# A change to a kernel

A Trainium2 kernel in Tile for eight cores. Each change is traced through the code before it is run; then its result is given, and at the end why.

## The inputs

From the reference program:

~~~python
D_MODEL = 2048
BATCH = 1
SEQ = 256
DEPTH = 2
CHUNK = 64
N_META = 16
N_A_LAYERS = DEPTH // 2
N_B_LAYERS = DEPTH - N_A_LAYERS
SSD_EXPAND = 2
SSD_D_INNER = SSD_EXPAND * D_MODEL
SSD_HEADDIM = 64
SSD_HEADS = SSD_D_INNER // SSD_HEADDIM
SSD_GROUPS = 8
SSD_HEADS_PER_GROUP = SSD_HEADS // SSD_GROUPS
SSD_STATE = 128
SSD_CONV = 4
SSD_CONV_DIM = SSD_D_INNER + 2 * SSD_GROUPS * SSD_STATE
SSD_IN_DIM = SSD_D_INNER + SSD_CONV_DIM + SSD_HEADS
SB_HEAD_DIM = 128
SB_HEADS = D_MODEL // SB_HEAD_DIM
SB_WIDTH = SB_HEADS * SB_HEAD_DIM
Q_BLOCK = 128
FFN_HIDDEN = -(-8 * D_MODEL // (3 * 256)) * 256
EPS = 1e-6
kernel_name = "yoco_ssd_stickbreaking_hybrid"
_drawn_inputs = setup_float32
def setup_float32(seed: int = 0) -> dict:
    key = jax.random.key(0)
    ks = jax.random.split(key, 24)
    f32 = jnp.float32
    def nrm(k, shape, scale):
        return jax.random.normal(k, shape, f32) * scale
    x = nrm(ks[0], (BATCH, SEQ, D_MODEL), 1.0)
    meta_tokens = nrm(ks[1], (N_META, D_MODEL), 1.0)
    norm_mix = 1.0 + nrm(ks[2], (DEPTH, D_MODEL), 0.02)
    norm_ffn = 1.0 + nrm(ks[3], (DEPTH, D_MODEL), 0.02)
    ssd_in_proj = nrm(ks[4], (N_A_LAYERS, D_MODEL, SSD_IN_DIM), D_MODEL ** -0.5)
    ssd_conv_w = nrm(ks[5], (N_A_LAYERS, SSD_CONV, SSD_CONV_DIM), SSD_CONV ** -0.5)
    ssd_conv_b = nrm(ks[6], (N_A_LAYERS, SSD_CONV_DIM), 0.02)
    dt0 = jnp.exp(jax.random.uniform(ks[7], (N_A_LAYERS, SSD_HEADS), f32,
                                     math.log(1e-3), math.log(1e-1)))
    ssd_dt_bias = dt0 + jnp.log(-jnp.expm1(-dt0))
    ssd_a_log = jnp.log(jax.random.uniform(ks[8], (N_A_LAYERS, SSD_HEADS), f32, 1.0, 16.0))
    ssd_d = 1.0 + nrm(ks[9], (N_A_LAYERS, SSD_HEADS), 0.02)
    ssd_norm = 1.0 + nrm(ks[10], (N_A_LAYERS, SSD_D_INNER), 0.02)
    ssd_out_proj = nrm(ks[11], (N_A_LAYERS, SSD_D_INNER, D_MODEL), SSD_D_INNER ** -0.5)
    kv_norm = 1.0 + nrm(ks[12], (D_MODEL,), 0.02)
    w_kv = nrm(ks[13], (D_MODEL, 2 * SB_WIDTH), D_MODEL ** -0.5)
    sb_w_q = nrm(ks[14], (N_B_LAYERS, D_MODEL, SB_WIDTH), D_MODEL ** -0.5)
    sb_w_o = nrm(ks[15], (N_B_LAYERS, SB_WIDTH, D_MODEL), SB_WIDTH ** -0.5)
    ffn_gate_up = nrm(ks[16], (DEPTH, D_MODEL, 2 * FFN_HIDDEN), D_MODEL ** -0.5)
    ffn_down = nrm(ks[17], (DEPTH, FFN_HIDDEN, D_MODEL), FFN_HIDDEN ** -0.5)
    final_norm = 1.0 + nrm(ks[18], (D_MODEL,), 0.02)
    return {"x": x, "meta_tokens": meta_tokens, "norm_mix": norm_mix, "norm_ffn": norm_ffn,
            "ssd_in_proj": ssd_in_proj, "ssd_conv_w": ssd_conv_w, "ssd_conv_b": ssd_conv_b,
            "ssd_dt_bias": ssd_dt_bias, "ssd_a_log": ssd_a_log, "ssd_d": ssd_d,
            "ssd_norm": ssd_norm, "ssd_out_proj": ssd_out_proj, "kv_norm": kv_norm,
            "w_kv": w_kv, "sb_w_q": sb_w_q, "sb_w_o": sb_w_o, "ffn_gate_up": ffn_gate_up,
            "ffn_down": ffn_down, "final_norm": final_norm}
def setup_float32(seed=0):
    import zlib
    import numpy as np
    out = dict(_drawn_inputs(seed))
    spreads = {}
    factors = {'norm_ffn': 3.654,
     'ssd_d': 4.469,
     'ssd_norm': 3.376,
     'kv_norm': 19.421,
     'final_norm': 8.083}
    for name, (base, spread) in spreads.items():
        noise = np.random.default_rng([zlib.crc32(name.encode()), seed]).standard_normal(out[name].shape)
        drawn = base * np.exp(spread * noise) if base else spread * noise
        out[name] = __import__('jax').numpy.asarray(drawn.astype(out[name].dtype))
    for name, factor in factors.items():
        out[name] = (out[name] * factor).astype(out[name].dtype)
    return out
def setup_inputs():
    return {k: jnp.asarray(v).astype(jnp.bfloat16) for k, v in setup_float32(0).items()}
~~~

## The kernel

This version passes the check below. Parts that the changes do not touch are left out, as marked.

~~~python
from contextlib import ExitStack
import ml_dtypes
import numpy as np
import concourse.bass as bass
from concourse import mybir
BF = mybir.dt.bfloat16
FH = mybir.dt.float16
F32 = mybir.dt.float32
AF = mybir.ActivationFunctionType
ALU = mybir.AluOpType
AX = ("core_a", "core_b", "hbm")
GROUPS = [list(range(8))]
EPS = 1e-6
L = 272
HALVES = ((0, 144), (144, 128))
CHUNKS = ((0, 16), (16, 128), (144, 128))
def input_shard_spec():
    return {
# ... lines 19 to 25 left out
        "sb_w_q": (None, None, AX),
        "sb_w_o": (None, None, AX),
# ... lines 28 to 35 left out
        (r > c),
        -(r >= c).astype(np.float32),
        (r < c),
        np.where(r >= c, -1e30, 0.0),
        np.full((128, 128), 1.0 / 2048.0),
        np.full((128, 128), -1.0),
        np.full((128, 128), 1.0),
    ]
    return np.concatenate([np.asarray(m, np.float32) for m in mats], axis=1).astype(
        ml_dtypes.bfloat16
    )
# ... lines 47 to 53 stand in the diff
    wp = es.enter_context(tc.sbuf_pool(name="wp", bufs=1))
    cp = es.enter_context(tc.sbuf_pool(name="cp", bufs=1))
    ap_ = es.enter_context(tc.sbuf_pool(name="act", bufs=1))
    pm = es.enter_context(tc.psum_pool(name="pm", bufs=4))
    pq = es.enter_context(tc.psum_pool(name="pq", bufs=4))
    early = ExitStack()
    tp = early.enter_context(tc.sbuf_pool(name="early", bufs=1))
    def acc():
        return pm.tile([128, 512], F32, name="ps_mm", tag="mm")
    def sm():
# ... lines 64 to 69 stand in the diff
    def dep(later, earlier):
        tc.add_manual_dep(
            later.ins, earlier.ins.name,
            mybir.DependencyInfo(mybir.DependencyClass.Sync, mybir.DependencyReason.DATA),
            reason="weight pacing",
        )
    hist = []
    def wload(dst, src, pace=3):
        d = SP.dma_start(out=dst, in_=src)
        if pace and len(hist) >= pace:
            dep(d, hist[-pace])
        hist.append(d)
    def send(items, stream=0):
        with tc.collective(
            replica_groups=GROUPS, shared_outs=[d for d, _, _ in items], sems=len(items)
        ) as cc:
            incs = []
            for k, (d, s_, dims) in enumerate(items):
                f, r = dims.split(" ", 1)
                pat = f"R {dims} -> S {f} R {r}" if f != "1" else f"R p {r} -> S (R p) {r}"
# ... lines 90 to 102 stand in the diff
    idh = cp.tile([128, 128], FH, name="idh")
    V.tensor_copy(idh[:], cst[:, 0, :])
    IDN, TRI, U, NL, SU, NEG, MEAN, NONE, ONES = (cst[:, i, :] for i in range(9))
    stk = cp.tile([80, 128], BF, name="stk")
    def rows(ap):
        return ap.rearrange("(a p) -> a p", p=128)
    cw, cb = ins["ssd_conv_w"], ins["ssd_conv_b"]
    S.dma_start(out=stk[0:16, :], in_=rows(ins["norm_mix"][0, :]))
    for k in range(4):
        P.dma_start(out=stk[24 + 4 * k : 28 + 4 * k, :], in_=rows(cw[0, k, bass.ds(gpid * 512, 512)]))
    P.dma_start(out=stk[40:44, :], in_=cw[0, :, bass.ds(gpid * 128 + 4096, 128)])
    P.dma_start(out=stk[44:48, :], in_=cw[0, :, bass.ds(gpid * 128 + 5120, 128)])
    S.dma_start(out=stk[16:20, :], in_=ins["norm_ffn"][:, :].rearrange("l (a p) -> (l a) p", p=128))
    S.dma_start(out=stk[20:24, :], in_=rows(ins["ssd_norm"][0, :]))
    S.dma_start(out=stk[48:64, :], in_=rows(ins["kv_norm"][:]))
    S.dma_start(out=stk[64:80, :], in_=rows(ins["norm_mix"][1, :]))
    dtb = cp.tile([128, 8], BF, name="dtb")
    alog = cp.tile([128, 8], BF, name="alog")
    dsk = cp.tile([128, 4], BF, name="dsk")
    S.dma_start(out=dtb[:], in_=ins["ssd_dt_bias"][0:1, :].to_broadcast([128, 8]))
    S.dma_start(out=alog[:], in_=ins["ssd_a_log"][0:1, :].to_broadcast([128, 8]))
    cbr = cp.tile([1, 6, 128], BF, name="cbr")
    P.dma_start(
        out=cbr[:, 0:4, :], in_=cb[0:1, bass.ds(gpid * 512, 512)].rearrange("o (a p) -> o a p", p=128)
    )
    P.dma_start(out=cbr[:, 4, :], in_=cb[0:1, bass.ds(gpid * 128 + 4096, 128)])
    P.dma_start(out=cbr[:, 5, :], in_=cb[0:1, bass.ds(gpid * 128 + 5120, 128)])
    dv = ins["ssd_d"][0:1, :].rearrange("o (i h) -> o h i", h=2)
    with nc.allow_non_contiguous_dma(reason="8 head scalars"):
        P.dma_start(out=dsk[0:64, :], in_=dv[:, 0, :].to_broadcast([64, 4]))
        P.dma_start(out=dsk[64:128, :], in_=dv[:, 1, :].to_broadcast([64, 4]))
    xo = tp.tile([128, 2, 256], BF, name="xo", tag="xe")
    xom = tp.tile([16, 256], BF, name="xom")
    P.dma_start(
        out=xo[:], in_=ins["x"][0, :, bass.ds(gpid * 256, 256)].rearrange("(t p) c -> p t c", p=128)
    )
    P.dma_start(out=xom[:], in_=ins["meta_tokens"][:, bass.ds(gpid * 256, 256)])
    gfin = cp.tile([128, 256], BF, name="gfin")
    P.dma_start(out=gfin[:], in_=ins["final_norm"][:].unsqueeze(0).to_broadcast([128, 256]))
    ip = ins["ssd_in_proj"][0].rearrange("(k p) c -> p k c", p=128)
    w_bc = wp.tile([128, 16, 264], BF, name="w_bc", tag="wbc")
    w_x = wp.tile([128, 16, 512], BF, name="w_x", tag="wx")
    w_z = wp.tile([128, 16, 512], BF, name="w_z", tag="wz")
    SP.dma_start(out=w_bc[:, :, 256:264], in_=ip[:, :, bass.ds(pid * 8 + 10240, 8)])
    for q in range(4):
        ks = slice(4 * q, 4 * q + 4)
        wload(w_x[:, ks, :], ip[:, ks, bass.ds(pid * 512 + 4096, 512)], 0)
    for q in range(2):
        ks = slice(8 * q, 8 * q + 8)
        wload(w_bc[:, ks, 0:128], ip[:, ks, bass.ds(pid * 128 + 8192, 128)], 0)
    for q in range(2):
        ks = slice(8 * q, 8 * q + 8)
        wload(w_bc[:, ks, 128:256], ip[:, ks, bass.ds(pid * 128 + 9216, 128)], 0)
    for q in range(4):
        ks = slice(4 * q, 4 * q + 4)
        wload(w_z[:, ks, :], ip[:, ks, bass.ds(pid * 512, 512)], 0)
    w_out = wp.tile([128, 8, 4, 256], BF, name="w_out")
    wo_ = ins["ssd_out_proj"][0].rearrange("(r i p) c -> p r i c", i=4, p=128)
# ... lines 161 to 178 stand in the diff
        for i in range(5):
            wload(w[:, :, i, :], src[i * 128 : i * 128 + 128])
        wload(w[0:64, :, 5, :], src[640:704])
        return w
    idf = cp.tile([128, 128], F32, name="idf")
    V.tensor_copy(idf[:], IDN)
    onef = cp.tile([8, 128], F32, name="onef")
    V.memset(onef[:], 1.0 / 2048.0)
    onr = cp.tile([1, 144], FH, name="onr")
    V.memset(onr[:], 1.0)
    gv = cp.tile([128, 80], F32, name="gv")
    gssd = cp.tile([128, 4], F32, name="gssd")
    dgd = tp.tile([128, 4, 128], BF, name="dgd")
    dskf = cp.tile([128, 4], F32, name="dskf")
    aneg = cp.tile([128, 8], F32, name="aneg")
    pre = tp.tile([128, 6, L + 3], FH, name="pre")
# ... lines 195 to 225 stand in the diff
            for a in range(2):
                kt = 2 * k2 + a
                cs = slice(kt * 128, kt * 128 + 128)
                o = a * n
                if h == 0:
                    T.transpose(pt[:, o : o + 16], xnm[:, cs], idh[0:16, 0:16])
                    T.transpose(pt[:, o + 16 : o + 144], xn[:, 0, cs], idh[:])
                else:
                    T.transpose(pt[:, o : o + 128], xn[:, 1, cs], idh[:])
            for a in range(2):
                kt = 2 * k2 + a
                o = a * n
                if a:
# ... lines 239 to 245 stand in the diff
    dab = cp.tile([128, 3, 8], F32, name="dab")
    S.activation(aneg[:], alog[:], AF.Exp)
    V.tensor_scalar(aneg[:], aneg[:], -1.0, None, op0=ALU.mult)
    pd = sm()
    for j, (h, t0) in enumerate(((0, 0), (0, 16), (1, 0))):
        for kt in range(16):
            T.matmul(
                pd[:, 8 * j : 8 * j + 8], uT[h][:, kt, t0 : t0 + 128], w_bc[:, kt, 256:264],
                start=(kt == 0), stop=(kt == 15),
            )
    def b3(ap):
        return ap.unsqueeze(1).to_broadcast([128, 3, 8])
    V.tensor_tensor(dtv[:], pd[:, 0:24].rearrange("p (j h) -> p j h", h=8), b3(dtb[:]), op=ALU.add)
    S.activation(dab[:], dtv[:], AF.Abs)
    S.activation(dab[:], dab[:], AF.Exp, scale=-1.0)
    S.activation(dab[:], dab[:], AF.Ln, bias=1.0)
    V.scalar_tensor_tensor(dtv[:], dtv[:], 0.0, dab[:], op0=ALU.max, op1=ALU.add)
    V.tensor_scalar(dt8[:], dtv[:], 0.125, None, op0=ALU.mult)
    V.tensor_tensor(dA[:], dtv[:], b3(aneg[:]), op=ALU.mult)
    dgc = tp.tile([128, 4, 6, 128], BF, name="dgc", tag="dgc")
    for i in (0, 1, 2, 3, 4, 5):
# ... lines 267 to 288 stand in the diff
        if j > 0:
            pe = sm()
            for i in range(4):
                T.matmul(
                    pe[:, i * n : i * n + n], daxf[0:n, i * 128 : i * 128 + 128], TRI[0:n, 0:n],
                    start=True, stop=True,
                )
            e1[j] = tp.tile([128, 4, n], FH, name=f"e1{j}")
            S.activation(e1[j][:], pe[:, 0 : 4 * n].rearrange("p (i q) -> p i q", q=n), AF.Exp)
        if j < 2:
            p2 = sm()
            T.matmul(p2[0:n, 0:8], U[0:n, 0:n], dA[0:n, j, :], start=True, stop=True)
            e2[j] = tp.tile([128, 8], F32, name=f"e2{j}")
            S.activation(e2[j][0:n, :], p2[0:n, 0:8], AF.Exp)
        dec[j] = tp.tile([128, 8, n], FH, name=f"dec{j}")
        for hh in range(2):
            pseg = sm()
            hs = slice(4 * hh, 4 * hh + 4)
            pv = pseg[0:n, 0 : 4 * n].rearrange("p (h q) -> p h q", q=n)
            T.matmul(pv, U[0:n, 0:n], vv[j][0:n, hs, :], start=True, stop=True)
            S.activation(dec[j][0:n, hs, :], pv, AF.Exp)
        if j == 1:
            nonlocal el
            pl = sm()
            T.matmul(pl[:, 0:512], ONES[0:n, :], daxf[0:n, :], start=True, stop=True)
            el = tp.tile([128, 512], FH, name="el")
            S.activation(el[:], pl[:, 0:512], AF.Exp)
    act = [tp.tile([128, 6, n], FH, name=f"act{h}") for h, (t0, n) in enumerate(HALVES)]
    zg = [tp.tile([128, 4, n], FH, name=f"zg{h}") for h, (t0, n) in enumerate(HALVES)]
    def in_tile(i, h):
        t0, n = HALVES[h]
        ps = acc()
        for kt in range(16):
            w = (
                w_x[:, kt, i * 128 : i * 128 + 128]
                if i < 4
                else w_bc[:, kt, (i - 4) * 128 : (i - 4) * 128 + 128]
            )
            T.matmul(ps[:, 0:n], w, uT[h][:, kt, :], start=(kt == 0), stop=(kt == 15))
        if i % 2:
            S.copy(pre[:, i, 3 + t0 : 3 + t0 + n], ps[:, 0:n])
        else:
            V.tensor_copy(pre[:, i, 3 + t0 : 3 + t0 + n], ps[:, 0:n])
    def silu2(dst, src, n):
        th = tp.tile([128, 144], F32, name="th", bufs=2)
        S.activation(th[:, 0:n], src, AF.Tanh, scale=0.5)
        V.scalar_tensor_tensor(dst, th[:, 0:n], 1.0, src, op0=ALU.add, op1=ALU.mult)
    def conv(i, h):
        t0, n = HALVES[h]
        pc = sm()
        T.matmul(pc[:, 0:n], cbr[:, i, :], onr[:, 0:n], start=True, stop=False)
        for k in range(4):
            T.matmul(
                pc[:, 0:n], dgc[:, k, i, :], pre[:, i, t0 + k : t0 + k + n], start=False, stop=(k == 3)
            )
        silu2(act[h][:, i, :], pc[:, 0:n], n)
    def z_tile(i, h):
        t0, n = HALVES[h]
        ps = acc()
        for kt in range(16):
            T.matmul(
                ps[:, 0:n], w_z[:, kt, i * 128 : i * 128 + 128], uT[h][:, kt, :],
                start=(kt == 0), stop=(kt == 15),
            )
        silu2(zg[h][:, i, :], ps[:, 0:n], n)
    mine_g = [ap_.tile([128, 4, n], FH, name=f"mg{h}") for h, (t0, n) in enumerate(HALVES)]
    recv_g = [ap_.tile([128, 8, 4, n], FH, name=f"rg{h}", tag=f"rg{h}") for h, (t0, n) in enumerate(HALVES)]
    xd, bt, Sst, gt = {}, {}, {}, {}
    for h in range(2):
        gt[h] = tp.tile([128, 4, HALVES[h][1]], F32, name=f"gt{h}")
    def ssd_in(j):
        t0, n = CHUNKS[j]
        h = 0 if j < 2 else 1
        sl = slice(t0 - HALVES[h][0], t0 - HALVES[h][0] + n)
        px = pq.tile([128, 1024], FH, name="px", tag="sm")
        for i in range(4):
            T.transpose(px[0:n, i * 128 : i * 128 + 128], act[h][:, i, sl], idh[:])
        if j < 2:
# ... lines 367 to 375 stand in the diff
        )
        V.tensor_tensor(
            dec[j][0:n], dec[j][0:n],
            cbm[0:n, 0:n].unsqueeze(1).to_broadcast([n, 8, n]), op=ALU.mult,
        )
        if j < 2:
            bt[j] = tp.tile([128, 128], FH, name=f"bt{j}")
            S.copy(bt[j][0:n, :], px[0:n, 512:640])
    def ssd_y(j):
        t0, n = CHUNKS[j]
        h = 0 if j < 2 else 1
        sl = slice(t0 - HALVES[h][0], t0 - HALVES[h][0] + n)
        py = acc()
        for i in range(4):
            T.matmul(
                py[:, i * n : i * n + n], dgd[:, i, :], act[h][:, i, sl],
                start=(i == 0), stop=False, skip_group_check=True,
            )
        if j > 0:
            pof = sm()
            for i in range(4):
                T.matmul(
                    pof[:, i * n : i * n + n], Sst[j - 1][:, i * 128 : i * 128 + 128], act[h][:, 5, sl],
                    start=True, stop=True,
                )
        for hd in range(8):
            po = (hd % 2) * 64
            T.matmul(
                py[po : po + 64, (hd // 2) * n : (hd // 2) * n + n], xd[j][0:n, hd, :], dec[j][0:n, hd, :],
                start=False, stop=True, skip_group_check=True,
            )
# ... lines 407 to 415 stand in the diff
        t0, n = CHUNKS[j]
        xe = tp.tile([128, 8, 64], FH, name="xe", tag="xe", bufs=1)
        P.tensor_tensor(xe[0:n], xd[j][0:n], bc_heads(e2[j][0:n, :], n, 64), op=ALU.mult)
        ps = sm()
        T.matmul(ps[:, 0:512], bt[j][0:n, :], xe[0:n].rearrange("p h d -> p (h d)"), start=True, stop=True)
        Sst[j] = tp.tile([128, 512], FH, name=f"Sst{j}")
        if j == 0:
            V.tensor_copy(Sst[j][:], ps[:, 0:512])
        else:
            P.tensor_tensor(el[:], el[:], Sst[0][:], op=ALU.mult)
# ... lines 426 to 444 stand in the diff
        cs = slice(a * 128, a * 128 + 128)
        T.transpose(pt[:, 0:16], xom[:, cs], IDN[0:16, 0:16])
# ... lines 447 to 459 stand in the diff
    for i in (1, 2, 3, 4):
        conv(i, 0)
    in_tile(0, 1)
    conv(5, 0)
    in_tile(1, 1)
    ssd_in(0)
    ssd_in(1)
# ... lines 467 to 499 stand in the diff
            if g is None:
                V.tensor_copy(mh[:, a, :], hout[:, a, :])
            else:
                V.tensor_scalar(mh[:, a, :], hout[:, a, :], gv[:, g + a : g + a + 1], None, op0=ALU.mult)
# ... lines 504 to 536 stand in the diff
            self.wm = wp.tile([128, 16, 2, 64], BF, name=f"w_mix{layer}", tag="wbc")
            self.r3 = [ap_.tile([128, 8, 3, n], FH, name=f"r3{layer}{h}", tag=f"rg{h}") for h, n in enumerate(ns)]
            self.r2 = [ap_.tile([128, 8, 2, n], FH, name=f"r2{layer}{h}", tag=f"r2{h}") for h, n in enumerate(ns)]
            self.r1 = [ap_.tile([64, 8, n], FH, name=f"r1{layer}{h}", tag=f"r1{h}") for h, n in enumerate(ns)]
            self.m3 = [lt.tile([128, 3, n], FH, name="m3", tag=f"m3{h}", bufs=1) for h, n in enumerate(ns)]
            self.m2 = [lt.tile([128, 2, n], FH, name="m2", tag=f"m2{h}", bufs=1) for h, n in enumerate(ns)]
# ... lines 543 to 549 stand in the diff
                self.R = row_scale(self.rs[hf], n)
            R = self.R
            ps = acc()
            if i == 5:
                for kt in range(16):
                    T.matmul(
                        ps[:, 0:n], self.wm[:, kt].rearrange("p s c -> p (s c)"),
                        self.rh[hf][:, kt // 2, kt % 2, :], start=(kt == 0), stop=(kt == 15),
                    )
# ... lines 559 to 565 stand in the diff
                            ps[:, s_ * n : s_ * n + n], w[:, kt, s_, c : c + 128],
                            self.rh[hf][:, kt // 2, kt % 2, :], start=(kt == 0), stop=(kt == 15),
                        )
                g_, u_, m, R1, R2 = ps[:, 0:n], ps[:, n : 2 * n], 128, R[:], R[:]
                dst = self.m3[hf][:, i, :] if i < 3 else self.m2[hf][:, i - 3, :]
            gr = lt.tile([128, 144], F32, name="gr")
            ur = lt.tile([128, 144], F32, name="ur")
            th = lt.tile([128, 144], F32, name="thf")
            V.tensor_tensor(gr[0:m, 0:n], g_, R1, op=ALU.mult)
            S.activation(th[0:m, 0:n], gr[0:m, 0:n], AF.Tanh, scale=0.5)
            V.tensor_tensor(ur[0:m, 0:n], u_, R2, op=ALU.mult)
            V.scalar_tensor_tensor(gr[0:m, 0:n], th[0:m, 0:n], 1.0, gr[0:m, 0:n], op0=ALU.add, op1=ALU.mult)
            V.tensor_tensor(dst, gr[0:m, 0:n], ur[0:m, 0:n], op=ALU.mult)
# ... lines 579 to 591 left out
    h1 = cp.tile([128, 2, L], F32, name="h1", tag="ho")
    rh1, rs1 = stream_tiles("h1", (144, 128), 1)
    def out_proj(hf):
        t0, n = HALVES[hf]
        p2 = []
        for a in range(2):
            ps = acc()
            for r in range(8):
                for i in range(4):
                    T.matmul(
                        ps[:, 0:n], w_out[:, r, i, a * 128 : a * 128 + 128], recv_g[hf][:, r, i, :],
                        start=(r == 0 and i == 0), stop=(r == 7 and i == 3),
                    )
            p2.append(ps[:, 0:n])
# ... lines 606 to 619 stand in the diff
    h2 = cp.tile([128, 2, L], F32, name="h2", tag="he")
    rh2, rs2 = stream_tiles("h2", (144, 128), 2)
    def down0(hf):
        t0, n = HALVES[hf]
        ps = acc()
        ks = list(f0.kpairs(hf))
        for kk, (r, i, m, src) in enumerate(ks):
            for a in range(2):
                T.matmul(
                    ps[:, a * n : a * n + n], w_dn0[0:m, r, i, a * 128 : a * 128 + 128], src,
                    start=(kk == 0 and a == 0), stop=(kk == len(ks) - 1), skip_group_check=True,
                )
        sl = slice(t0, t0 + n)
# ... lines 633 to 658 stand in the diff
            hs = slice(hd * 128, hd * 128 + 128)
            ps = acc()
            for kt in range(16):
                T.matmul(
                    ps[:, 0:n], w_kv[:, kt, 0, hs].bitcast(FH), rh2[hf][:, kt // 2, kt % 2, :],
                    start=(kt == 0), stop=(kt == 15),
                )
            V.tensor_tensor(kT[:, hd, sl], ps[:, 0:n], R[:], op=ALU.mult)
        for hd in range(2):
            hs = slice(hd * 128, hd * 128 + 128)
            ps = acc()
            for kt in range(16):
                T.matmul(
                    ps[:, 0:128], w_qo[:, 0, kt, hs].bitcast(FH),
                    rh2[hf][:, kt // 2, kt % 2, q0 : q0 + 128], start=(kt == 0), stop=(kt == 15),
                )
            V.scalar_tensor_tensor(
                qT[:, hd, hf * 128 : hf * 128 + 128], ps[:, 0:128], 128.0**-0.5, R[:, q0 : q0 + 128],
                op0=ALU.mult, op1=ALU.mult,
            )
        for hd in range(2):
            hs = slice(hd * 128, hd * 128 + 128)
            ps = acc()
            for kt in range(16):
                T.matmul(
                    ps[:, 0:n], w_kv[:, kt, 1, hs].bitcast(FH), rh2[hf][:, kt // 2, kt % 2, :],
                    start=(kt == 0), stop=(kt == 15),
                )
            V.tensor_tensor(vT[:, hd, sl], ps[:, 0:n], R[:], op=ALU.mult)
    def v_tok(hf):
        for j in ((0, 1), (2,))[hf]:
            t0, n = CHUNKS[j]
            pv = pq.tile([128, 1024], FH, name="pv", tag="sm")
            for hd in range(2):
                T.transpose(pv[0:n, hd * 128 : hd * 128 + 128], vT[:, hd, t0 : t0 + n], idh[:])
            V.tensor_copy(vt[0:n, j, :], pv[0:n, 0:256])
    mine_o = [ap_.tile([128, 2, 128], FH, name=f"mo{h}") for h in range(2)]
    recv_o = [ap_.tile([128, 8, 2, 128], FH, name=f"ro{h}", tag=f"rg{h}") for h in range(2)]
    sp, att = {}, {}
    def att_z(hf):
        qs = slice(hf * 128, hf * 128 + 128)
        ab = {}
        pz = {}
        tiles = list(range(hf + 2))
        for j in tiles:
            t0, n = CHUNKS[j]
            pz[j] = sm()
            for hd in range(2):
                T.matmul(
                    pz[j][0:n, hd * 128 : hd * 128 + 128], kT[:, hd, t0 : t0 + n], qT[:, hd, qs],
# ... lines 709 to 714 left out
            s_ = lt.tile([128, 2, 128], FH, name="spt", tag=f"sp{j}{hf}", bufs=1)
# ... lines 716 to 724 left out
    def att_e(hf):
        qs = slice(hf * 128, hf * 128 + 128)
        tiles = list(range(hf + 2))
        for j in reversed(tiles):
            t0, n = CHUNKS[j]
            pE = sm()
            for hd in range(2):
                o_ = pE[0:n, hd * 128 : hd * 128 + 128]
                last = j == tiles[-1]
                T.matmul(o_, kT[:, hd, t0 : t0 + n], qT[:, hd, qs], start=True, stop=False)
                for j2 in tiles[j + 1 :]:
                    m = CHUNKS[j2][1]
                    T.matmul(o_, NONE[0:m, 0:n], sp[hf, j2][0:m, hd, :], start=False, stop=False)
                T.matmul(o_, NL[0:n, 0:n], sp[hf, j][0:n, hd, :], start=False, stop=not last)
                if last:
                    T.matmul(o_, IDN[0:n, 0:n], NEG[0:n, 0:128], start=False, stop=True)
            a_ = lt.tile([128, 2, 128], FH, name="att", tag=f"att{j}", bufs=1)
            S.activation(a_[0:n].rearrange("p h q -> p (h q)"), pE[0:n, 0:256], AF.Exp)
            att[j] = a_
    def att_o(hf):
        tiles = list(range(hf + 2))
        po = acc()
        for hd in range(2):
            for j in reversed(tiles):
                n = CHUNKS[j][1]
# ... lines 750 to 755 left out
    h3 = cp.tile([128, 2, 256], F32, name="h3", tag="ho")
    rh3, rs3 = stream_tiles("h3", (128, 128), 1)
    def w_o(hf):
        p2 = []
        for a in range(2):
            ps = acc()
            for kt in range(16):
                T.matmul(
                    ps[:, 0:128], w_qo[:, 1, kt, a * 128 : a * 128 + 128], recv_o[hf][:, kt // 2, kt % 2, :],
                    start=(kt == 0), stop=(kt == 15),
                )
            p2.append(ps[:, 0:128])
# ... lines 768 to 772 left out
    att_z(0)
    v_tok(0)
    down0(1)
    w_dn1 = load_dn(1)
    att_e(0)
    att_o(0)
    kvq(1)
    att_z(1)
    v_tok(1)
    w_o(0)
# ... lines 783 to 795 stand in the diff
    h3t = cp.tile([128, 2, 256], F32, name="h3t", tag="he")
    for t in range(2):
        pt = sm()
        for a in range(2):
            T.transpose(pt[:, a * 128 : a * 128 + 128], h3[:, a, t * 128 : t * 128 + 128], idf[:])
        S.copy(h3t[:, t, :], pt[:, 0:256])
    recv_f = [ap_.tile([128, 8, 129], F32, name=f"rf{h}", tag=f"h0{h}") for h in range(2)]
    def down1(hf):
        ps = acc()
        ks = list(f1.kpairs(hf))
        for kk, (r, i, m, src) in enumerate(ks):
            T.matmul(ps[:, 0:256], src, w_dn1[0:m, r, i, :], start=(kk == 0), stop=(kk == len(ks) - 1))
        h4 = lt.tile([128, 256], F32, name="h4", bufs=1)
        V.scalar_tensor_tensor(h4[:], ps[:, 0:256], 0.5, h3t[:, hf, :], op0=ALU.mult, op1=ALU.add)
        mf = ap_.tile([128, 129], F32, name=f"mf{hf}")
        jk = lt.tile([128, 256], BF, name="jk", bufs=1)
        S.activation(jk[:], h4[:], AF.Square, accum_out=mf[:, 128:129])
        V.tensor_tensor(mf[:, 0:128].bitcast(BF), h4[:], gfin[:], op=ALU.mult)
        send([(recv_f[hf][:], mf[:], "p c")])
    def final(hf):
        st = lt.tile([128, 1], F32, name="st")
        V.tensor_reduce(
            st[:], recv_f[hf][:, :, 128:129].rearrange("p r o -> p (r o)"),
            axis=mybir.AxisListType.X, op=ALU.add,
        )
        rsqrt(st[:], st[:], 1.0 / 2048.0)
        fo = ap_.tile([128, 8, 256], BF, name="fo", tag=f"rg{hf}")
        V.tensor_scalar(fo[:], recv_f[hf][:, :, 0:128].bitcast(BF), st[:], None, op0=ALU.mult)
        SP.dma_start(out=out[0, hf * 128 : hf * 128 + 128, :], in_=fo[:].rearrange("p r c -> p (r c)"))
    f1.unit(1, 0)
    f1.unit(1, 1)
    f1.unit(1, 2)
    f1.send3(1)
    down1(0)
    f1.unit(1, 3)
    f1.unit(1, 5)
    f1.unit(1, 4)
    f1.send2(1)
# ... lines 834 to 836 left out
~~~

## The check

Each version is built for the chip and then run in the instruction-level simulator with its race detector on. The run must end, and the outputs must be finite and agree with the reference within bounds. A version can fail by a data race, a semaphore race, a deadlock, NaN or inf, wrong values, a read of memory that it has not written, or a refusal by the build. The simulator fills memory that was never written with NaN and refuses most reads of bytes that still belong to an earlier tile. Tile gives a tile its slot at its first write; tiles of one tag take their slots in the order in which the code first writes them, while other ready work may be reordered; a deadlock over slots is found when the kernel is built. The race detector takes semaphore waits and drains, with what follows from them, as order. Queue order serves between TensorE's matmuls and transposes, except in the row-tile case below; on another engine it does not order a compute instruction's write after an earlier compute instruction's read, whatever the distance. It also counts as data races, when nothing orders them, two engines on one PSUM bank and 32-partition quadrant, reads included; two matmuls from different row tiles of one tiling mode into one bank and quadrant; and two Pool instructions in which different Q7 cores both read or both write the same 16 partitions, the cores being counted from each operand's start partition. A wait on an engine's compute instruction covers its earlier compute instructions. Most reads of SBUF or PSUM bytes last written under another tensor's name are refused, padding included.

## Change 1, to the kernel above

~~~diff
--- before.py
+++ after.py
@@ -47,7 +47,7 @@
 def kernel(tc, ins, outs):
     nc = tc.nc
     with ExitStack() as es:
-        es.enter_context(tc.manual_schedule(engines={mybir.EngineType.PE, mybir.EngineType.SP}))
+        es.enter_context(tc.manual_schedule(engines={getattr(mybir.EngineType, e) for e in ("PE", "SP", "Activation", "DVE", "Pool")}))
         _body(tc, nc, ins, outs[0], es)
 def _body(tc, nc, ins, out, es):
     V, S, P, T, SP = nc.vector, nc.scalar, nc.gpsimd, nc.tensor, nc.sync
@@ -64,6 +64,10 @@
         return pq.tile([128, 512], F32, name="ps_sm", tag="sm")
     epst = cp.tile([128, 1], F32, name="epst")
     V.memset(epst[:], EPS)
+    def ln_set():
+        S.preload_act_table_set("natural_log_exp_and_others")
+    def tanh_set():
+        S.preload_act_table_set("exp_and_others")
     def rsqrt(dst, src, scale=1.0):
         S.activation(dst, src, AF.Ln, bias=epst[0 : dst.shape[0], :], scale=scale)
         S.activation(dst, dst, AF.Exp, scale=-0.5)
@@ -90,13 +94,19 @@
                 incs.append(cc.remote_dma_broadcast_einops(d, s_, remote_sem=cc.sems[k], repeat=pat))
             for k, (d, _, _) in enumerate(items):
                 cc.wait_inc(cc.sems[k], incs[k], acquire=[d])
-    pid = SP.partition_id()
-    gpid = P.partition_id()
-    xin = wp.tile([128, 3, 2048], BF, name="xin", tag="wgu2")
+    xin = wp.tile([128, 3, 2048], BF, name="xin", tag="wgu1")
     xm, xt = xin[0:16, 2, :], xin[:, 0:2, :]
     SP.dma_start(out=xt[:, 0, :], in_=ins["x"][0, 0:128, :])
     SP.dma_start(out=xm, in_=ins["meta_tokens"][:, :])
     SP.dma_start(out=xt[:, 1, :], in_=ins["x"][0, 128:256, :])
+    pid = SP.partition_id()
+    gpid = P.partition_id()
+    warm = tp.tile([128, 512], BF, name="warm", tag="sq")
+    V.memset(warm[:], 0.0)
+    pw = sm()
+    for _ in range(14):
+        T.matmul(pw[:], warm[:, 0:128], warm[:], start=True, stop=True)
+    ln_set()
     ctab = nc.inline_tensor(const_table(), name="consts")
     cst = cp.tile([128, 9, 128], BF, name="cst")
     S.dma_start(out=cst[:], in_=ctab[:, :].rearrange("p (a f) -> p a f", f=128))
@@ -161,18 +171,17 @@
     for q in range(4):
         rs = slice(2 * q, 2 * q + 2)
         wload(w_out[:, rs], wo_[:, rs], 3)
-    GC = ((0, 256), (256, 256), (512, 192))
-    def load_gu(layer):
+    GC = ((0, 256), (256, 448))
+    def load_gu(layer, gi):
         src = ins["ffn_gate_up"][layer].rearrange("(k p) c -> p k c", p=128)
-        ws = []
-        for gi, (c0, cn) in enumerate(GC):
-            w = wp.tile([128, 16, 2, cn], BF, name=f"w_gu{layer}{gi}", tag=f"wgu{gi}")
-            for q in range(2):
-                ks = slice(8 * q, 8 * q + 8)
-                wload(w[:, ks, 0, :], src[:, ks, bass.ds(pid * 704 + c0, cn)])
-                wload(w[:, ks, 1, :], src[:, ks, bass.ds(pid * 704 + 5632 + c0, cn)])
-            ws.append(w)
-        return ws
+        c0, cn = GC[gi]
+        w = wp.tile([128, 16, 2, cn], BF, name=f"w_gu{layer}{gi}", tag=f"wgu{gi}")
+        nq = 2 + 2 * gi
+        for q in range(nq):
+            ks = slice(16 // nq * q, 16 // nq * (q + 1))
+            wload(w[:, ks, 0, :], src[:, ks, bass.ds(pid * 704 + c0, cn)])
+            wload(w[:, ks, 1, :], src[:, ks, bass.ds(pid * 704 + 5632 + c0, cn)])
+        return w
     def load_dn(layer):
         w = tp.tile([128, 8, 6, 256], BF, name=f"w_dn{layer}", tag="wdn", bufs=1)
         src = ins["ffn_down"][layer].rearrange("(r f) c -> f r c", f=704)
@@ -195,31 +204,33 @@
     V.memset(pre[:, :, 0:3], 0.0)
     ss0 = cp.tile([128, 3, 2], F32, name="ss0")
     V.memset(ss0[:], 1.0)
-    junk = tp.tile([128, 2, 1024], BF, name="junk", tag="dgc")
+    junk = tp.tile([128, 2048], BF, name="junk", tag="dgc")
     def square_v(dst, src, jk):
         V.scalar_tensor_tensor(jk, src, 1.0, src, op0=ALU.mult, op1=ALU.mult, accum_out=dst)
     def square_s(dst, src, jk):
         S.activation(jk, src, AF.Square, accum_out=dst)
-    for j in (1, 2):
-        square_s(ss0[:, j, 0:1], xt[:, j - 1, 0:1024], junk[:, 0, :])
-        square_v(ss0[:, j, 1:2], xt[:, j - 1, 1024:2048], junk[:, 1, :])
-        if j == 1:
-            square_s(ss0[0:16, 0, 0:1], xm[:, 0:1024], junk[0:16, 0, :])
-            square_v(ss0[0:16, 0, 1:2], xm[:, 1024:2048], junk[0:16, 1, :])
+    SQ = 1408
     r0 = cp.tile([128, 3], F32, name="r0")
+    xn, xnm = xt.bitcast(FH), xm.bitcast(FH)
+    def sq_row(dst, src, n):
+        square_s(dst[:, 0:1], src[:, 0:SQ], junk[0:n, 0:SQ])
+        square_v(dst[:, 1:2], src[:, SQ:], junk[0:n, SQ:])
+    sq_row(ss0[:, 1, :], xt[:, 0, :], 128)
+    sq_row(ss0[0:16, 0, :], xm, 16)
     V.tensor_tensor(r0[:, 0:2], ss0[:, 0:2, 0], ss0[:, 0:2, 1], op=ALU.add)
     rsqrt(r0[:, 0:2], r0[:, 0:2], 1.0 / 2048.0)
+    V.tensor_scalar(xn[:, 0, :], xt[:, 0, :], r0[:, 1:2], None, op0=ALU.mult)
+    V.tensor_scalar(xnm, xm, r0[0:16, 0:1], None, op0=ALU.mult)
+    sq_row(ss0[:, 2, :], xt[:, 1, :], 128)
     V.tensor_tensor(r0[:, 2:3], ss0[:, 2:3, 0], ss0[:, 2:3, 1], op=ALU.add)
     rsqrt(r0[:, 2:3], r0[:, 2:3], 1.0 / 2048.0)
-    xn, xnm = xt.bitcast(FH), xm.bitcast(FH)
-    V.tensor_scalar(xn[:, 0, :], xt[:, 0, :], r0[:, 1:2], None, op0=ALU.mult)
-    V.tensor_scalar(xnm, xm, r0[0:16, 0:1], None, op0=ALU.mult)
-    V.tensor_scalar(xn[:, 1, :], xt[:, 1, :], r0[:, 2:3], None, op0=ALU.mult)
     pst = pq.tile([128, 1024], BF, name="pst", tag="sm")
     T.transpose(pst[:, 0:80], stk[:], IDN[0:80, 0:80])
     V.tensor_copy(gv[:], pst[:, 0:80])
     uT = [tp.tile([128, 16, n], FH, name=f"uT{h}") for h, (t0, n) in enumerate(HALVES)]
     for h in range(2):
+        if h == 1:
+            V.tensor_scalar(xn[:, 1, :], xt[:, 1, :], r0[:, 2:3], None, op0=ALU.mult)
         for k2 in range(8):
             pt = pq.tile([128, 1024], FH, name="pt", tag="sm")
             n = HALVES[h][1]
@@ -239,7 +250,7 @@
                     V.tensor_scalar(uT[h][:, kt, :], pt[:, o : o + n], gv[:, kt : kt + 1], None, op0=ALU.mult)
                 else:
                     S.activation(uT[h][:, kt, :], pt[:, o : o + n], AF.Copy, scale=gv[:, kt : kt + 1])
-    w_gu0 = load_gu(0)
+    w_gu0 = [load_gu(0, 0), load_gu(0, 1)]
     dt8 = cp.tile([128, 3, 8], F32, name="dt8")
     dA = cp.tile([128, 3, 8], FH, name="dA")
     dtv = cp.tile([128, 3, 8], F32, name="dtv")
@@ -267,22 +278,22 @@
         for k in range(4):
             o = 24 + 4 * k + i if i < 4 else 40 + 4 * (i - 4) + k
             V.tensor_scalar(dgc[:, k, i, :], IDN, gv[:, o : o + 1], None, op0=ALU.mult)
-    V.tensor_scalar(dskf[:], dsk[:], 0.5, None, op0=ALU.mult)
-    for i in range(4):
-        V.tensor_scalar(dgd[:, i, :], IDN, dskf[:, i : i + 1], None, op0=ALU.mult)
     V.tensor_scalar(gssd[:], gv[:, 20:24], 0.5, None, op0=ALU.mult)
     def bc_heads(ap, n, w):
         return ap.unsqueeze(2).to_broadcast([n, 8, w])
     dax, vv, dec, e1, e2 = {}, {}, {}, {}, {}
     el = None
-    for j, (t0, n) in enumerate(CHUNKS):
-        dax[j] = tp.tile([128, 8, 64], FH, name=f"dax{j}")
+    def prep(j):
+        t0, n = CHUNKS[j]
+        dax[j] = tp.tile([128, 8, 64], FH, name=f"dax{j}", tag="dax", bufs=2)
         V.tensor_copy(dax[j][0:n], bc_heads(dA[0:n, j, :], n, 64))
         vv[j] = tp.tile([128, 8, n], FH, name=f"vv{j}", tag="vv" if j else "vv0", bufs=1)
         P.tensor_tensor(
             vv[j][0:n], bc_heads(dA[0:n, j, :], n, n),
             TRI[0:n, 0:n].unsqueeze(1).to_broadcast([n, 8, n]), op=ALU.mult,
         )
+    prep(0)
+    prep(1)
     def decays(j):
         t0, n = CHUNKS[j]
         daxf = dax[j][:].rearrange("p h d -> p (h d)")
@@ -367,9 +378,9 @@
             T.transpose(px[0:n, 512:640], act[h][:, 4, sl], idh[:])
         pcb = sm()
         T.matmul(pcb[0:n, 0:n], act[h][:, 4, sl], act[h][:, 5, sl], start=True, stop=True)
-        cbm = tp.tile([128, 128], FH, name="cbm", bufs=2)
+        cbm = tp.tile([128, 128], FH, name="cbm", bufs=1)
         V.tensor_tensor(cbm[0:n, 0:n], pcb[0:n, 0:n], TRI[0:n, 0:n], op=ALU.mult)
-        xd[j] = tp.tile([128, 8, 64], FH, name=f"xd{j}")
+        xd[j] = tp.tile([128, 8, 64], FH, name=f"xd{j}", tag=f"xd{j % 2}")
         V.tensor_tensor(
             xd[j][0:n], px[0:n, 0:512].rearrange("p (h d) -> p h d", d=64),
             bc_heads(dt8[0:n, j, :], n, 64), op=ALU.mult,
@@ -407,9 +418,9 @@
         pyv = py[:, 0 : 4 * n].rearrange("p (i q) -> p i q", q=n)
         g_ = gt[h][:, :, sl]
         if j > 0:
-            V.tensor_tensor(e1[j][:], e1[j][:], pof[:, 0 : 4 * n].rearrange("p (i q) -> p i q", q=n), op=ALU.mult)
-            V.tensor_tensor(e1[j][:], e1[j][:], pyv, op=ALU.add)
-            V.tensor_tensor(g_, e1[j][:], zg[h][:, :, sl], op=ALU.mult)
+            V.tensor_tensor(g_, e1[j][:], pof[:, 0 : 4 * n].rearrange("p (i q) -> p i q", q=n), op=ALU.mult)
+            V.tensor_tensor(g_, g_, pyv, op=ALU.add)
+            V.tensor_tensor(g_, g_, zg[h][:, :, sl], op=ALU.mult)
         else:
             V.tensor_tensor(g_, pyv, zg[h][:, :, sl], op=ALU.mult)
     def ssd_state(j):
@@ -426,19 +437,33 @@
             V.tensor_tensor(Sst[j][:], el[:], ps[:, 0:512], op=ALU.add)
     def gate_send(h):
         n = HALVES[h][1]
-        sq = tp.tile([128, 4, 144], BF, name="sq", bufs=1)
+        sq = tp.tile([128, 4, 144], BF, name="sq", tag="sq", bufs=1)
         S.activation(sq[:, :, 0:n], gt[h][:], AF.Square)
         pn = sm()
         for i in range(4):
             T.matmul(pn[:, 0:n], MEAN, sq[:, i, 0:n], start=(i == 0), stop=(i == 3))
         rg = tp.tile([128, 144], F32, name="rgn", bufs=1)
+        ln_set()
         rsqrt(rg[:, 0:n], pn[:, 0:n])
+        tanh_set()
         for i in range(4):
             V.scalar_tensor_tensor(
                 mine_g[h][:, i, :], gt[h][:, i, :], gssd[:, i : i + 1], rg[:, 0:n],
                 op0=ALU.mult, op1=ALU.mult,
             )
         send([(recv_g[h][:], mine_g[h][:], "p i c")])
+    in_tile(0, 0)
+    in_tile(1, 0)
+    decays(0)
+    in_tile(2, 0)
+    decays(1)
+    prep(2)
+    in_tile(3, 0)
+    decays(2)
+    tanh_set()
+    V.tensor_scalar(dskf[:], dsk[:], 0.5, None, op0=ALU.mult)
+    for i in range(4):
+        V.tensor_scalar(dgd[:, i, :], IDN, dskf[:, i : i + 1], None, op0=ALU.mult)
     hres = cp.tile([128, 2, L], F32, name="hres", tag="he")
     for a in range(2):
         pt = pq.tile([128, 1024], BF, name="pt", tag="sm")
@@ -447,13 +472,6 @@
         T.transpose(pt[:, 16:144], xo[:, 0, cs], IDN)
         T.transpose(pt[:, 144:272], xo[:, 1, cs], IDN)
         V.tensor_copy(hres[:, a, :], pt[:, 0:L])
-    in_tile(0, 0)
-    in_tile(1, 0)
-    decays(0)
-    in_tile(2, 0)
-    decays(1)
-    in_tile(3, 0)
-    decays(2)
     in_tile(4, 0)
     conv(0, 0)
     in_tile(5, 0)
@@ -467,33 +485,30 @@
     in_tile(2, 1)
     in_tile(3, 1)
     ssd_state(0)
+    for i in range(4):
+        z_tile(i, 0)
+    ssd_y(0)
+    ssd_y(1)
     in_tile(4, 1)
     conv(0, 1)
     in_tile(5, 1)
     ssd_state(1)
     for i in (1, 2, 3, 4):
         conv(i, 1)
-    z_tile(0, 0)
+    gate_send(0)
+    z_tile(0, 1)
     conv(5, 1)
-    z_tile(1, 0)
-    z_tile(2, 0)
-    z_tile(3, 0)
-    z_tile(0, 1)
-    ssd_y(0)
-    ssd_y(1)
+    z_tile(1, 1)
     ssd_in(2)
-    z_tile(1, 1)
     z_tile(2, 1)
-    gate_send(0)
     z_tile(3, 1)
-    ssd_y(2)
     def stream_tiles(name, ns, sstag):
         rh = [ap_.tile([128, 8, 2, n], BF, name=f"{name}{h}", tag=f"h0{h}") for h, n in enumerate(ns)]
         rs = [ap_.tile([8, n], F32, name=f"{name}ss{h}", tag=f"ss{sstag}{h}") for h, n in enumerate(ns)]
         return rh, rs
     def finish_half(ps2, hf, hin, hout, n, g, rh, rs, scale):
-        sq = lt.tile([128, 2, 144], BF, name="sqh")
-        mh = lt.tile([128, 2, n], BF, name="mh", tag=f"mh{hf}", bufs=1)
+        sq = ap_.tile([128, 2, 144], BF, name="sqh", tag="sqh")
+        mh = ap_.tile([128, 2, n], BF, name="mh", tag=f"mh{hf}")
         for a in range(2):
             V.scalar_tensor_tensor(hout[:, a, :], ps2[a], scale, hin[:, a, :], op0=ALU.mult, op1=ALU.add)
             S.activation(sq[:, a, 0:n], hout[:, a, :], AF.Square)
@@ -504,33 +519,24 @@
         pn = sm()
         for a in range(2):
             T.matmul(pn[0:1, 0:n], ONES[:, 0:1], sq[:, a, 0:n], start=(a == 0), stop=(a == 1))
-        ms = lt.tile([1, n], F32, name="ms", tag=f"ms{hf}", bufs=1)
+        ms = ap_.tile([1, n], F32, name="ms", tag=f"ms{hf}")
         V.tensor_copy(ms[:], pn[0:1, 0:n])
         send([(rh[hf][:], mh[:], "p a c"), (rs[hf][:], ms[:], "1 c")])
-    def row_scale(rs, n):
+    def row_scale(rs, n, tanh=True):
         pn = sm()
         T.matmul(pn[:, 0:n], onef[:], rs[:], start=True, stop=True)
         R = lt.tile([128, n], F32, name="R", tag="R")
+        ln_set()
         rsqrt(R[:], pn[:, 0:n])
+        if tanh:
+            tanh_set()
         return R
-    gate_send(1)
-    early.close()
-    lt = es.enter_context(tc.sbuf_pool(name="late", bufs=2, reuse_waits="tile"))
-    tp = lt
-    w_dn0 = load_dn(0)
     w_kv = wp.tile([128, 16, 2, 256], BF, name="w_kv", tag="wx")
     wk = ins["w_kv"].rearrange("(k p) c -> p k c", p=128)
     for q in range(2):
         ks = slice(8 * q, 8 * q + 8)
         for s_ in range(2):
             wload(w_kv[:, ks, s_, :], wk[:, ks, bass.ds(pid * 256 + s_ * 2048, 256)])
-    w_qo = wp.tile([128, 2, 16, 256], BF, name="w_qo", tag="wz")
-    wq_ = ins["sb_w_q"][0].rearrange("(k p) c -> p k c", p=128)
-    wo2 = ins["sb_w_o"][0].rearrange("(k p) c -> p k c", p=128)
-    for m, src in enumerate((wq_, wo2)):
-        for q in range(2):
-            ks = slice(8 * q, 8 * q + 8)
-            wload(w_qo[:, m, ks], src[:, ks])
     class Ffn:
         def __init__(self, layer, w, rh, rs, ns):
             self.layer, self.w, self.rh, self.rs, self.ns = layer, w, rh, rs, ns
@@ -543,7 +549,7 @@
             self.m1 = [lt.tile([64, n], FH, name="m1", tag=f"m1{h}", bufs=1) for h, n in enumerate(ns)]
         def mix(self):
             for s_ in range(2):
-                V.tensor_copy(self.wm[:, :, s_, :], self.w[2][:, :, s_, 128:192])
+                V.tensor_copy(self.wm[:, :, s_, :], self.w[1][:, :, s_, 384:448])
         def unit(self, hf, i):
             n = self.ns[hf]
             if i == 0:
@@ -559,7 +565,7 @@
                 g_, u_, m, R1, R2 = ps[0:64, 0:n], ps[64:128, 0:n], 64, R[0:64, :], R[64:128, :]
                 dst = self.m1[hf][:]
             else:
-                w, c = self.w[i // 2], (i % 2) * 128
+                w, c = self.w[i >= 2], (i - 2 * (i >= 2)) * 128
                 for s_ in range(2):
                     for kt in range(16):
                         T.matmul(
@@ -606,14 +612,27 @@
         sl = slice(t0, t0 + n)
         finish_half(p2, hf, hres[:, :, sl], h1[:, :, sl], n, 16, rh1, rs1, 1.0)
     out_proj(0)
+    ssd_y(2)
+    gate_send(1)
+    early.close()
+    lt = es.enter_context(tc.sbuf_pool(name="late", bufs=2, reuse_waits="tile"))
+    tp = lt
+    w_dn0 = load_dn(0)
+    w_qo = wp.tile([128, 2, 16, 256], BF, name="w_qo", tag="wz")
+    wq_ = ins["sb_w_q"][0].rearrange("(k p) c -> p k c", p=128)
+    wo2 = ins["sb_w_o"][0].rearrange("(k p) c -> p k c", p=128)
+    for m, src in enumerate((wq_, wo2)):
+        for q in range(2):
+            ks = slice(8 * q, 8 * q + 8)
+            wload(w_qo[:, m, ks], src[:, ks])
     f0 = Ffn(0, w_gu0, rh1, rs1, (144, 128))
-    f0.mix()
     f0.unit(0, 0)
     f0.unit(0, 1)
     out_proj(1)
     f0.unit(0, 2)
     f0.send3(0)
     f0.unit(0, 3)
+    f0.mix()
     f0.unit(0, 5)
     f0.unit(0, 4)
     f0.send2(0)
@@ -633,26 +652,36 @@
         finish_half(
             [ps[:, a * n : a * n + n] for a in range(2)], hf, h1[:, :, sl], h2[:, :, sl], n, None, rh2, rs2, 0.5
         )
+    def scale_kv(k0, k1):
+        for kt in range(k0, k1):
+            V.tensor_scalar(w_kv[:, kt].bitcast(FH), w_kv[:, kt], gv[:, 48 + kt : 49 + kt], None, op0=ALU.mult)
+    def scale_q(k0, k1):
+        for kt in range(k0, k1):
+            S.activation(w_qo[:, 0, kt].bitcast(FH), w_qo[:, 0, kt], AF.Copy, scale=gv[:, 64 + kt : 65 + kt])
     f0.unit(1, 0)
+    scale_kv(0, 4)
     f0.unit(1, 1)
+    w_gu1 = [load_gu(1, 0)]
+    scale_kv(4, 8)
     f0.unit(1, 2)
     f0.send3(1)
     down0(0)
-    for kt in range(16):
-        V.tensor_scalar(w_kv[:, kt].bitcast(FH), w_kv[:, kt], gv[:, 48 + kt : 49 + kt], None, op0=ALU.mult)
-        S.activation(w_qo[:, 0, kt].bitcast(FH), w_qo[:, 0, kt], AF.Copy, scale=gv[:, 64 + kt : 65 + kt])
     f0.unit(1, 3)
+    scale_kv(8, 12)
+    scale_q(0, 8)
     f0.unit(1, 5)
+    scale_kv(12, 16)
+    scale_q(8, 16)
     f0.unit(1, 4)
+    w_gu1.append(load_gu(1, 1))
     f0.send2(1)
-    w_gu1 = load_gu(1)
     kT = lt.tile([128, 2, L], FH, name="kT", bufs=1)
     vT = lt.tile([128, 2, L], FH, name="vT", bufs=1)
     qT = lt.tile([128, 2, 256], FH, name="qT", bufs=1)
     vt = lt.tile([128, 3, 256], FH, name="vt", bufs=1)
     def kvq(hf):
         t0, n = HALVES[hf]
-        R = row_scale(rs2[hf], n)
+        R = row_scale(rs2[hf], n, False)
         sl = slice(t0, t0 + n)
         q0 = 16 if hf == 0 else 0
         for hd in range(2):
@@ -783,13 +812,13 @@
     att_e(1)
     att_o(1)
     f1 = Ffn(1, w_gu1, rh3, rs3, (128, 128))
-    f1.mix()
     f1.unit(0, 0)
     f1.unit(0, 1)
     f1.unit(0, 2)
     f1.send3(0)
     w_o(1)
     f1.unit(0, 3)
+    f1.mix()
     f1.unit(0, 5)
     f1.unit(0, 4)
     f1.send2(0)
~~~

### Trace

**Step 1. Hunks in order.**
- All five engines become manually scheduled.
- `ln_set`/`tanh_set` are added on `S`.
- `warm` (tag `sq`) feeds 14 matmuls into `pw`.
- `GC` becomes two groups, 256 and 448; `load_gu` loads one group.
- `junk` is flat, the squares split at 1408, and `xn[:, 1]` is scaled when h is 1.
- `prep(j)` replaces a loop; `dax` has two slots, `xd` tags `xd0`/`xd1`, `cbm` one slot. `ssd_y` accumulates in `gt`.
- `in_tile(0..3,0)`, decays, `dgd`, z tiles, `ssd_y` and `gate_send(0)` move.
- `sqh`, `mh`, `ms` go to `ap_`. `w_kv` loads earlier; `out_proj(0)`, `ssd_y(2)`, `gate_send(1)` precede the close of `early`.
- `mix` moves and reads `w[1]` 384:448. `scale_kv`/`scale_q` and the `w_gu1` loads are spread out.

**Step 2. Manual order and slots.** With every engine in code order, does some tile's first write wait for a reader that comes later in the code?
- `dax`: `dax[2]` takes `dax[0]`'s slot. `decays(0)` reads `daxf` only under `if j > 0` and `if j == 1`, so `dax[0]` has no reader.
- `vv[2]` takes `vv[1]`'s slot. `prep(2)` stands after `decays(1)`, whose two `pseg` matmuls are the last readers.
- `xd[2]` takes `xd[0]`'s slot. The readers of `xd[0]` are `ssd_state(0)` and `ssd_y(0)`, both before `ssd_in(2)`.
- `cbm`, one slot: each tile is consumed by the multiply into `dec[j]` before the next `ssd_in`.
- `sq`: `warm` is read only by the first 14 matmuls, long before `gate_send(0)`.
- `xe`: `hres` transposes `xo` before `ssd_state(0)` writes `xe`.

No first write among these precedes an old reader.

**Step 3. Weight slots on SP.**
- `w_gu01` takes `xin`'s slot. Its loads follow the uT loops, so the transposes of `xn` and `xnm` come first. SP stalls there, but those transposes need only x, `meta_tokens` and `cst`, whose loads are issued earlier.
- `w_kv` (tag `wx`) follows `in_tile(3,1)`, the last user of `w_x`. `w_qo` (tag `wz`) follows `z_tile(3,1)`.
- `load_gu(1, 0)` follows `f0.unit(1, 1)`, the last reader of `w[0]`; `load_gu(1, 1)` follows `f0.unit(1, 4)`, the last of `w[1]`.
- `w_mix0` is first written in `f0.mix()`, after every reader of `w_bc`; `w_mix1` in `f1.mix()`, after `f0.unit(1, 5)`.
- `dep(d, hist[-pace])` always names an earlier load.

SP never waits for something behind itself.

**Step 4. Group indices.** `nq = 2 + 2 * gi`: group 0 gives 2 loads of 8 rows, group 1 gives 4 of 4, so all 16 are covered. In `unit`, i=1 gives `w[0]`, c=128. For i=2 it is `w[1]`, c=0, and for i=4 c=256, ending at 384. `mix` takes 384:448, global 640:704. The old group 2 started at 512 and its 128:192 is the same 640:704. A bool list index is legal Python. The columns agree.

**Step 5. Prologue.** `sq_row(ss0[0:16, 0, :], xm, 16)` writes both columns of rows 0 to 15; the others hold 1.0 from the memset, so `r0[:, 0]` is finite. The two engines write disjoint ranges of `junk`, 0:1408 and 1408:2048. `xn[:, 0]` overwrites `xt[:, 0]` after its squares, and `sq_row` of row 2 reads `xt[:, 1]`, scaled later at h=1 before its transposes. `warm` is fully memset, and `pw` is [128, 512] fp32, one 2 KiB bank that nothing reads. No unwritten byte is read.

**Step 6. `ssd_y`.** The three operations on `g_` each take one PSUM tensor at most: `pof`, then `pyv`, then none. This matters, since the Trainium skill's PSUM page says a second PSUM input of a VectorE instruction reads as zeros. Output equals input with the same pattern, in fp32. `ssd_y(1)` has `Sst[0]` from `ssd_state(0)`, `e1[1]` from `decays(1)` and all four `zg[0]` tiles; `ssd_y(2)` has `Sst[1]`, and `dgd` is written before `ssd_y(0)`. The formula is unchanged.

**Step 7. `out_proj(0)` before `lt` exists.** Does it reach `lt`? `finish_half` now takes `sqh`, `mh`, `ms` from `ap_`; `row_scale` and `Ffn` do use `lt`, but first run after it opens. `gate_send(1)` still sees the old `tp`. `mh0` is reused by later calls, each after an earlier send in order. The sends run gate 0, h1 half 0, gate 1, h1 half 1 on every core, so no core's send depends on a later send of a peer. `f0.send3(0)` reuses `rg0` after `out_proj(0)` has read it. `rh1` takes `h0` tags not used before.

**Step 8. Space while `early` is open.** `ap_` grows by 576+576+512+576+512 = 2752 B; `early` loses 1024+1024+256 = 2304 B. Net +448 B, so a sum is due.
- `wp`: 8448+16384+16384+16384+16384+28672 = 102656.
- `cp` with 32 B padding: 7136 of small tiles and constants, plus 4352 for `he` and `ho` = 11488.
- `ap_`: 45664 (mg 2176, rg 17408, r2 8704, r1 4352, h0 8736, ss 2176, mo 1024, mf 1088) + 2752 = 48416.
- `early`: xe 1024, xom 512, dgd 1024, pre 3328, dgc 6144, uT 8704, dax 2048, vv 2304, e1 2048, e2 64, dec 4352, el 1024, act 3264, zg 2176, th 1152, gt 4352, cbm 256, xd 2048, bt 512, Sst 2048, sq 1152, rgn 576 = 50112.

Total 212672. The SBUF page gives about 208 KiB usable, 212992. It fits with little to spare, on the printed tiles. The late phase loses 3328 B from `lt` against the 2752 B.

**Step 9. Activation tables.** Does a preload leave a function outside its set? After `ln_set` come Square, Ln, Exp, Abs and Copy; after `tanh_set`, Tanh, Copy and Square. `final` calls `rsqrt` without `ln_set`, after `tanh_set`. The ScalarE page warns that a missing function gives a wrong result with no fault, but also that a back-end pass loads a table before each activation that needs one; the earlier version had no preload at all. That leaves cost, not values. Whether the builder accepts `preload_act_table_set` with these strings the skill does not say; `natural_log_exp_and_others` and `exp_and_others` are both listed set names.

**Step 10. In-place weight scaling.** `scale_kv` covers 0-4, 4-8, 8-12, 12-16 and `scale_q` 0-8, 8-16, each once. All are issued before `kvq` is even defined. V and S may stall on the loads, which wait only on earlier work. `mix` precedes `unit(0, 5)` in both layers.

**Step 11. Weighing.** No fault was found. The riskiest new access is `xd[2]` in `xd[0]`'s slot, closed by `ssd_y(0)` standing before `ssd_in(2)`. The remaining doubts are the narrow space margin and the preload call in the builder. The forecast is a pass.

Verdict before the run: it passes the check (chance of passing: 77 in 100).

### Result

The version passed the check.

## Why change 1 passed

A near version deadlocked:

~~~text
concourse.bass_interp.DeadlockException: Deadlock detected!
Tile xe_770 (needed by I-771, InstTensorTensor from kernel.py::426) is waiting for a slot of tag 'xe' (without tag= or offset=, a tile's tag is its name) of pool 'early' (bufs=1); all of that tag's slots are held by xo_169.
If the tiles on a line above must be live at the same time, raise bufs= for their tag or give some of them another tag.
Core 0, ins I-773, InstMatmult from kernel.py::428 deadlocked waiting for instruction I-771, InstTensorTensor from kernel.py::426 to complete in instruction I-773
[cut]
~~~

From that version to this one:

~~~diff
--- before.py
+++ after.py
@@ -284,5 +284,6 @@
     dax, vv, dec, e1, e2 = {}, {}, {}, {}, {}
     el = None
-    for j, (t0, n) in enumerate(CHUNKS):
+    def prep(j):
+        t0, n = CHUNKS[j]
         dax[j] = tp.tile([128, 8, 64], FH, name=f"dax{j}", tag="dax", bufs=2)
         V.tensor_copy(dax[j][0:n], bc_heads(dA[0:n, j, :], n, 64))
@@ -292,4 +293,6 @@
             TRI[0:n, 0:n].unsqueeze(1).to_broadcast([n, 8, n]), op=ALU.mult,
         )
+    prep(0)
+    prep(1)
     def decays(j):
         t0, n = CHUNKS[j]
@@ -455,4 +458,5 @@
     in_tile(2, 0)
     decays(1)
+    prep(2)
     in_tile(3, 0)
     decays(2)
@@ -461,4 +465,12 @@
     for i in range(4):
         V.tensor_scalar(dgd[:, i, :], IDN, dskf[:, i : i + 1], None, op0=ALU.mult)
+    hres = cp.tile([128, 2, L], F32, name="hres", tag="he")
+    for a in range(2):
+        pt = pq.tile([128, 1024], BF, name="pt", tag="sm")
+        cs = slice(a * 128, a * 128 + 128)
+        T.transpose(pt[:, 0:16], xom[:, cs], IDN[0:16, 0:16])
+        T.transpose(pt[:, 16:144], xo[:, 0, cs], IDN)
+        T.transpose(pt[:, 144:272], xo[:, 1, cs], IDN)
+        V.tensor_copy(hres[:, a, :], pt[:, 0:L])
     in_tile(4, 0)
     conv(0, 0)
@@ -487,12 +499,4 @@
     z_tile(0, 1)
     conv(5, 1)
-    hres = cp.tile([128, 2, L], F32, name="hres", tag="he")
-    for a in range(2):
-        pt = pq.tile([128, 1024], BF, name="pt", tag="sm")
-        cs = slice(a * 128, a * 128 + 128)
-        T.transpose(pt[:, 0:16], xom[:, cs], IDN[0:16, 0:16])
-        T.transpose(pt[:, 16:144], xo[:, 0, cs], IDN)
-        T.transpose(pt[:, 144:272], xo[:, 1, cs], IDN)
-        V.tensor_copy(hres[:, a, :], pt[:, 0:L])
     z_tile(1, 1)
     ssd_in(2)
~~~

The easiest place to break is the slot of tag `xe` in pool `early`. `xo` holds it from the x load until its last transposes in the `hres` block, and `ssd_state(0)` first writes `xe` into the same single slot (`bufs=1`).

PE issues in code order under `manual_schedule`. In the version that passes, `T.transpose(pt[:, 16:144], xo[:, 0, cs], IDN)` and its partner stand before `in_tile(4, 0)`, and so before `ssd_state(0)`. PE therefore finishes with `xo` first, and the Pool multiply gets the slot.

The near version had the `hres` block after `conv(5, 1)`, behind `ssd_state(0)`. Its message names the two lines of that cycle: `xe_770`, needed by I-771 (the `P.tensor_tensor` into `xe`), waits for a slot held by `xo_169`, and I-773, the matmul of `ssd_state`, waits for I-771. The matmul is ahead of the transposes on PE, and only those transposes free `xo_169`. The message gives no j, but this is `ssd_state(0)`: tiles of one tag are first written in code order, and `xo_169` still holds the slot. The rule, that a tile gets its slot at first write, comes from the check's text; the message shows it at work. Moving the `hres` block up breaks the cycle. The split of the loop into `prep` also differs, but it touches no tile that the printed part of the message names.

On a chip. No chip run of this version is shown, and a pass in the simulator leaves that open.

The trace in hindsight. The forecast was right. Step 2 decided it: "`hres` transposes `xo` before `ssd_state(0)` writes `xe`".

False: step 3, "those transposes need only x, `meta_tokens` and `cst`": the four `sm` slots behind the `pt` tiles are freed by copies scaled with `gv`, which needs the `stk` loads, issued earlier on S and P. Step 4, "group 0 gives 2 loads of 8 rows, group 1 gives 4 of 4": each trip calls `wload` twice, so 4 and 8. Step 6, "Output equals input with the same pattern, in fp32": the first multiply reads `e1[j]`, FH; only the other two are in place.

The sums of step 8 recount to 212672. The pass settles the space and preload doubts for the builder and simulator. Step 11 ranked `xd[2]` above `xe`.

To carry over. When blocks are moved in a kernel whose engines issue in code order, check for each single-slot tag that the last reader of the old tile stands, on its engine, ahead of any instruction that waits for the new tile.
